# A change to a kernel

A Trainium2 kernel in raw Bass. Each change is traced through the code before it is run; then its result is given, and at the end why.

## The inputs

From the reference program:

~~~python
D_MODEL = 1024
BATCH = 1
SEQ = 512
DEPTH = 2
GRID_W = 64
CTX_LEN = 256
HEAD_DIM = 64
GROUP_W = D_MODEL // 4
A_HEADS = GROUP_W // HEAD_DIM
A_KV = A_HEADS // 2
B_HEADS = GROUP_W // HEAD_DIM
B_KV = B_HEADS // 2
F_CH = 64
F_GROUPS = GROUP_W // F_CH
R_HEADS = GROUP_W // HEAD_DIM
MIX_W = 4 * GROUP_W
Q_BLOCK = 128
WINDOW = 128
RET_CHUNK = 128
ROPE_THETA = 10000.0
FF_DIM = -(-8 * D_MODEL // (3 * 256)) * 256
ALPHA = (2.0 * DEPTH) ** 0.25
BETA = (8.0 * DEPTH) ** -0.25
NORM_EPS = 1e-6
NEG_INF = -1e30
F32 = jnp.float32
SPLITS = (A_HEADS * HEAD_DIM, A_KV * HEAD_DIM, A_KV * HEAD_DIM,
          B_HEADS * HEAD_DIM, B_KV * HEAD_DIM, B_KV * HEAD_DIM,
          F_GROUPS * F_CH,
          GROUP_W, GROUP_W, GROUP_W, GROUP_W)
SPLIT_IDX = tuple(int(i) for i in np.cumsum(SPLITS)[:-1])
IN_W = sum(SPLITS)
kernel_name = 'hybrid_parallel_group_dit_block'
_drawn_inputs = setup_inputs
def setup_inputs(seed: int = 0) -> dict:
    key = jax.random.key(seed)
    ks = jax.random.split(key, 20)
    D = D_MODEL
    def nrm(k, shape, s):
        return jax.random.normal(k, shape, F32) * s
    gamma0 = 1.0 - 2.0 ** (-5.0 - jnp.arange(R_HEADS, dtype=F32))
    decay_logit = jnp.log(gamma0 / (1.0 - gamma0))
    return {
        'x': nrm(ks[0], (BATCH, SEQ, D), 1.0),
        'c': nrm(ks[1], (BATCH, D), 1.0),
        'ctx': nrm(ks[2], (BATCH, CTX_LEN, D), 1.0),
        'c_ctx': nrm(ks[3], (D,), 1.0),
        'w_mod': nrm(ks[4], (DEPTH, D, 6 * D), 0.5 * D ** -0.5),
        'b_mod': nrm(ks[5], (DEPTH, 6 * D), 0.02),
        'w_in': nrm(ks[6], (DEPTH, D, IN_W), D ** -0.5),
        'a_q_norm': 1.0 + nrm(ks[7], (DEPTH, HEAD_DIM), 0.02),
        'a_k_norm': 1.0 + nrm(ks[8], (DEPTH, HEAD_DIM), 0.02),
        'b_sink': nrm(ks[9], (DEPTH, B_HEADS), 0.5),
        'f_mix': nrm(ks[10], (DEPTH, F_GROUPS, F_CH, F_CH), F_CH ** -0.5),
        'r_decay': decay_logit[None, None, :] + nrm(ks[11], (DEPTH, 2, R_HEADS), 0.05),
        'r_gn_w': 1.0 + nrm(ks[12], (DEPTH, GROUP_W), 0.02),
        'w_out': nrm(ks[13], (DEPTH, MIX_W, D), BETA * MIX_W ** -0.5),
        'ln1_w': 1.0 + nrm(ks[14], (DEPTH, D), 0.02),
        'ln1_b': nrm(ks[15], (DEPTH, D), 0.02),
        'w_gate_up': nrm(ks[16], (DEPTH, D, 2 * FF_DIM), D ** -0.5),
        'w_down': nrm(ks[17], (DEPTH, FF_DIM, D), BETA * FF_DIM ** -0.5),
        'ln2_w': 1.0 + nrm(ks[18], (DEPTH, D), 0.02),
        'ln2_b': nrm(ks[19], (DEPTH, D), 0.02),
    }
def setup_inputs(seed=0):
    import zlib
    import numpy as np
    out = dict(_drawn_inputs(seed))
    spreads = {}
    factors = {'ctx': 3.921,
     'c_ctx': 2.954,
     'b_mod': 5.306,
     'a_q_norm': 33.922,
     'a_k_norm': 29.09,
     'b_sink': 25.64,
     'r_gn_w': 51.831}
    for name, (base, spread) in spreads.items():
        noise = np.random.default_rng([zlib.crc32(name.encode()), seed]).standard_normal(out[name].shape)
        drawn = base * np.exp(spread * noise) if base else spread * noise
        out[name] = __import__('jax').numpy.asarray(drawn.astype(out[name].dtype))
    for name, factor in factors.items():
        out[name] = (out[name] * factor).astype(out[name].dtype)
    return out
~~~

## The kernel

This version passes the check below. Parts that the changes do not touch are left out, as marked.

~~~python
from contextlib import ExitStack
import numpy as np
import concourse.bass as bass
from concourse import mybir
ALU = mybir.AluOpType
ACT = mybir.ActivationFunctionType
F32 = mybir.dt.float32
R32 = mybir.dt.float32r
AX = mybir.AxisListType.X
P = 128
D = 1024
DEPTH = 2
CTX, SEQ = 256, 512
TOK = CTX + SEQ
NT = TOK // P
# ... lines 16 to 19 left out
HALF = FC // 2
KC = D // P
# ... lines 22 to 24 left out
NEG = -1e30
RING = 8
LAT = list(range(CT, NT))
ALL = list(range(NT))
SEGMENTS = {"win": [4] * 9, "modB": [0] * 8, "modG": [0] * 4, "wout": [4] * 4,
            "gu0": [4] * HALF, "dn0": [4, 4, 3] * 2, "gu1": [4] * HALF, "dn1": [4, 4, 3] * 2}
# ... lines 31 to 36 stand in the diff
        order.append((l, "win"))
        if l == 0:
# ... lines 39 to 53 stand in the diff
            (0, 1): [(1, "modA", 2), (1, "modA", 3)] + [(1, "modB", i) for i in range(4)]
                    + [(1, "modG", i) for i in range(2)],
            (1, 0): [(1, "modC", 0), (1, "modC", 1)], (1, 1): []}
def streams_of(item):
    return 2 if item[0] < DEPTH - 1 or item[1] == "modA" else 1
def ffn_plan():
    when, unit = {}, 0
    for half, items in FFN_MODS.items():
        total = sum(4 * 2 * streams_of(item) for item in items)
        spent, when[half] = 0, [[] for _ in range(HALF)]
        for n, item in enumerate(items):
            for part in range(4):
                when[half][spent * (HALF - 2) // total].append((unit, n, item, part))
# ... lines 67 to 69 left out
FFN_WHEN = ffn_plan()
# ... lines 71 to 102 left out
def build(nc, x, c, ctx_in, c_ctx, w_mod, b_mod, w_in, a_q_norm, a_k_norm, b_sink, f_mix, r_decay,
# ... lines 104 to 106 left out
    with stack:
        base = (nc.sbuf_base + 63) // 64 * 64
        at = [base]
        def place(name, shape, dt=F32, offset=None):
            size = int(np.prod(shape[1:])) * 4
            if offset is None:
                offset = at[0]
                at[0] += (size + 31) // 32 * 32
            return nc.alloc_sbuf_tensor_at(name, shape, dt, offset=offset)
        X = place("resid", [P, NT, D])
        act_hi = place("act_hi", [P, KC, TOK], R32)
        HI_END = at[0]
        act_lo = place("act_lo", [P, KC, TOK], R32)
# ... lines 120 to 123 left out
        stage = place("stage", [P, 2, 2048])
        ring_hi = place("ring_hi", [P, RING, 512], R32)
        ring_lo = place("ring_lo", [P, RING, 512], R32)
        PR = at[0]
# ... lines 128 to 130 left out
        qk_attn = {"A": place("qk_A", [P, 3, TOK], offset=PR), "B": place("qk_B", [P, 3, TOK], offset=PR + 12288)}
        v_attn = {"A": place("v_A", [P, NT, P], offset=PR + 9216), "B": place("v_B", [P, NT, P], offset=PR + 21504)}
        q_ret = place("q_ret", [P, 2, TOK], offset=PR + 24576)
        k_ret = place("k_ret", [P, 2, TOK], offset=PR + 30720)
        v_ret = place("v_ret", [P, NT, 256], offset=PR + 36864)
        gate_ret = place("gate_ret", [P, 2, TOK], offset=PR + 43008)
        u_four = place("u_four", [P, 2, TOK], offset=PR + 49152)
        post = place("post", [P, 2, 512], offset=PR + 55296)
        rope_grid = place("rope_grid", [P, 4, 2, HD], offset=PR + 60160)
        pre = place("pre", [P, NT, 512], offset=BR)
# ... lines 141 to 145 left out
        delta = place("delta", [P, 1152], offset=PR + 55296)
        ctx_part = place("ctx_part", [P, 640], offset=PR + 60160)
        strip = [place("strip0", [P, 2, 896], offset=PR + 12288), place("strip1", [P, 2, 896], offset=BR)]
        strip_ctx = [place("strip_ctx0", [P, 2, 640], offset=PR + 19456), place("strip_ctx1", [P, 2, 640], offset=BR + 7168)]
        decayed = place("decayed", [P, 2, 2, 512], offset=PR)
        dft_a = place("dft_a", [P, 3, 2, 512], offset=PR)
        four_ab = place("four_ab", [P, NT, 512], offset=HI_END - 12288)
        chan = place("chan", [P, 2, P], offset=LO_END - 2048)
        mix_bd = place("mix_bd", [P, 2, P], offset=LO_END - 1024)
        o_ret = place("o_ret", [P, 2, TOK], offset=PR + 49152)
        gn_sq = place("gn_sq", [P, TOK], offset=PR + 8192)
# ... lines 157 to 162 stand in the diff
        hs_lo = place("hs_lo", [P, 3, TOK], R32, offset=PR + 49152)
        xn = place("xn", [P, 2, D], offset=PR + 39936)
        hbuf = place("hbuf", [P, 2, D], offset=PR + 48128)
        bc = place("bc", [P, 4, D], offset=BR)
        mod_stage = place("mod_stage", [P, 2, 2, 512], offset=PR + 39936)
        mod_acc_ffn = place("mod_acc_ffn", [P, 3, 2, 512], offset=PR + 48128)
        ident_r = place("ident_r", [P, P], R32)
        ident = ident_r[:, :].bitcast(F32)
        rope_seq = place("rope_seq", [P, 4, 2, HD])
        mask_r = place("mask_r", [P, 2, P], R32)
# ... lines 173 to 175 left out
        st = place("st", [P, NT, 34])
        c_row = place("c_row", [2 * KC, P], offset=PR + 56320)
        b_rows = place("b_rows", [DEPTH * 48, P], offset=PR + 56832)
        xnT = place("xnT", [P, KC, TOK], offset=PR)
        mod_rows = place("mod_rows", [P, 2, 512], offset=PR + 48128)
        start_mod = [place(f"start_mod{i}", [P, 2048], offset=(PR + 24576, LO_END - 12288, BR, BR + 8192)[i]) for i in range(4)]
        b_col = place("b_col", [P, DEPTH * 48])
        ones = place("ones", [P, 1])
        c_silu = place("c_silu", [P, 2, KC])
        c_pairs = place("c_pairs", [P, 2 * KC + 32])
        pick_row = place("pick_row", [P, 2])
        mod_col = place("mod_col", [P, 4, KC, 2])
        ssq = place("ssq", [P, NT, 6])
        rms = place("rms", [P, NT, 6])
# ... lines 190 to 196 left out
        sink_r = place("sink_r", [P, 8], R32)
# ... lines 198 to 205 left out
        ps = stack.enter_context(nc.psum_tensor("ps", [P, 8, 512], F32))
        sems = {}
        def sem(*name):
            key = "_".join(str(n) for n in name)
            if key not in sems:
                sems[key] = stack.enter_context(nc.semaphore(key))
            return sems[key]
        c_in, const_in, ident_in = sem("c_in"), sem("const_in"), sem("ident_in")
        x_in = [sem("x_in", i) for i in range(NT)]
        start_mod_in = [sem("start_mod_in", i) for i in range(4)]
# ... lines 216 to 221 stand in the diff
        fill_read = sem("fill_read")
        ffn_mod_in = [sem("ffn_mod_in", 0), sem("ffn_mod_in", 1)]
        ffn_mod_used = sem("ffn_mod_used")
        c_ready = sem("c_ready")
        N_CONST = 4
        def tiles_of(l):
# ... lines 228 to 231 left out
            return [(0, 384), (384, 384)] if l < DEPTH - 1 else [(CTX, SEQ)]
        def kv_only(l, b, t):
            return l == DEPTH - 1 and b < 2 and t < CT
        def pre_count(l, b, n):
            return sum(len(block_tiles(l, a)) for a in range(b)) + n + 1
        def unit_wait(e, u):
# ... lines 238 to 244 stand in the diff
        COL_NO = {item: n for n, item in enumerate([(0, "modA", i) for i in START_BLOCKS] + [(0, "modB", i) for i in range(4)]
                                                   + [(1, "modA", i) for i in range(4)] + [(1, "modB", i) for i in range(4)])}
        def cols_done(l, seg):
            return max(COL_NO[(l, seg, i)] for i in range(4)) + 1
        def col_slots(item):
            l, seg, i = item
# ... lines 251 to 254 left out
        GATE_NO = {(l, seg, i): 4 * l + 2 * s + i for l in range(DEPTH) for s, seg in enumerate(("modG", "modC")) for i in range(2)}
# ... lines 256 to 264 left out
        def acc_wait(e, l, seg, p, n, nt, last_slot):
            if n == nt - 1:
                e.wait_ge(ring_used, last_slot + 1)
            else:
                need(e, seg + "_acc", l, p * (nt - 1) + n + 1)
        def win_last_slot(l, b):
            return SLOT0[(l, "win")] + (8 * b + 7 if b < 4 else 35)
# ... lines 272 to 288 left out
        def hid_slot(p, j):
# ... lines 290 to 293 left out
            return act_hi[:, s, :], act_lo[:, s, :]
        def hid_slot_wait(e, l, p, j):
            n, depth = (p % 2) * HALF + j, 3 if p < 2 else 8
            if n >= depth:
                m = n - depth
                e.wait_ge(ring_used, dn_slot(l, p - p % 2 + m // HALF, m % HALF) + 1)
            elif p >= 2:
                e.wait_ge(ring_used, SLOT0[(l, "gu1")] + 4 * (HALF - 1) + n // 2 + 1)
        def attn_pairs(l):
            pairs = []
            for g in "AB":
# ... lines 305 to 307 left out
                elif ctx:
# ... lines 309 to 311 left out
                for t, b in queries:
                    if t < CT:
                        keys = [0, 1]
                    elif g == "A":
                        keys = ALL
                    else:
                        keys = [0, 1] + [k for k in (t - 1, t, t + 1) if CT <= k < NT]
                    pairs.append((g, t, b, keys))
# ... lines 320 to 324 left out
        def chunks_to(l, i, which=(0, 1, 2)):
            return sum(c in which for pair in attn_pairs(l)[:i] for c in range(chunks(pair)))
        def attn_columns(l):
            return {4 * n + 6: item for n, item in enumerate(FILL[:4])} if l == 0 else {}
# ... lines 329 to 344 left out
        def ffn_sum_chunk(half, n):
            last = max(f for f in range(HALF) for _, m, _, part in FFN_WHEN[half][f] if m == n and part == 3)
# ... lines 347 to 360 left out
        def signals(name, l):
# ... lines 362 to 369 left out
            return {
                "win_acc": sum(blocks) - 4, "gate_silu": 2 * len(token_parts(l)), "wout_acc": 2 * (nt - 1), "dn_acc": 4 * (nt - 1),
                "pre_ready": sum(blocks), "post_ready": sum(blocks), "qk_T": sum(blocks),
                "qk_read": sum(blocks), "ssq_ready": NT, "squares": NT, "rms_sd": NT, "qkw_in": 32 if l == 0 else 48, "qkw_set": 1, "sink_set": 1,
# ... lines 374 to 382 left out
                "hid_hi": 4 * HALF, "hid_split": 4 * HALF, "wout_read": 2 * nt, "dn_read": 4 * nt,
            }[name]
        def need(e, name, l, n):
            before = NORMS[:NORMS.index(l)] if isinstance(l, tuple) else range(l)
            e.wait_ge(sem(name), n + sum(signals(name, k) for k in before))
        block = stack.enter_context(nc.Block())
        @block.sync
        def _(sp):
            def send(u, src):
                if u >= 2:
                    unit_release_wait(sp, u - 2)
                sp.dma_start(stage[:, u % 2, 0:src[1]].rearrange(src[2], **src[3]), src[0]).then_inc(unit_in[u % 2], 16)
# ... lines 395 to 397 left out
            def send_paired(u, w):
                unit_release_wait(sp, u - 2)
                src = w.rearrange("(g a b d) c -> a d g b c", g=2, a=2, b=2)
                for a in range(2):
                    for g in range(2):
                        dst = stage[a * HD:(a + 1) * HD, u % 2, g * 1024:(g + 1) * 1024].rearrange("p (b c) -> p b c", b=2)
# ... lines 404 to 419 left out
            sp.dma_start(c_row[0:KC, :], c[0].rearrange("(k p) -> k p", p=P)).then_inc(c_in, 16)
            sp.dma_start(c_row[KC:2 * KC, :], c_ctx.rearrange("(k p) -> k p", p=P)).then_inc(c_in, 16)
# ... lines 422 to 440 left out
            for l, seg in ORDER:
                u0 = UNIT0[(l, seg)]
# ... lines 443 to 446 left out
                    for i in range(2):
                        gate_bias(l + 1, "modG", i)
                if seg in MOD_BLOCKS:
                    for i, b in enumerate(MOD_BLOCKS[seg]):
                        if seg == "modG":
                            gate_bias(l, seg, i)
# ... lines 453 to 459 stand in the diff
                            send(u0 + i, rows(w_in[l], 0, 8, 2048, 256))
                elif seg == "wout":
                    for i in range(4):
                        if i % 2:
                            send(u0 + i, rows(w_out[l], 4, 4, (i // 2) * 512, 512))
                        else:
                            send_paired(u0 + i, w_out[l, 0:512, (i // 2) * 512:(i // 2 + 1) * 512])
                elif seg[:2] == "gu":
                    f0 = HALF * int(seg[2])
                    dst = [stage[:, q, :].rearrange("p (k g c) -> p k g c", k=KC, g=2) for q in range(2)]
                    def send_gu(e, f):
                        for h in range(2):
                            sp.dma_start(dst[(u0 + e) % 2][:, :, h, :], gu_src(l, h, f)).then_inc(unit_in[(u0 + e) % 2], 16)
                    for f in range(HALF):
                        unit_release_wait(sp, u0 + f - 2)
                        send_gu(f, f0 + f)
                else:
                    f0 = HALF * int(seg[2])
                    for i in range(6):
                        k0 = f0 + 4 * (i % 3)
                        send(u0 + i, rows(w_down[l], k0, SEGMENTS[seg][i], (i // 3) * 512, 512))
            for n, t in enumerate(LAT):
# ... lines 482 to 485 left out
        def _(pool):
            def split(g, par, j, n_hi):
                nc.gpsimd.tensor_scalar(ring_hi[:, g % RING, :], stage[:, par, j * 512:(j + 1) * 512], 1.0, 0.0,
                                        ALU.mult, ALU.add).then_inc(w_hi, 1)
                pool.wait_ge(w_hi, n_hi)
                nc.gpsimd.tensor_tensor(ring_lo[:, g % RING, :], stage[:, par, j * 512:(j + 1) * 512],
                                        ring_hi[:, g % RING, :].bitcast(F32), ALU.subtract).then_inc(w_ready, 1)
            def attention(l):
                for i, (g, t, b, keys) in enumerate(attn_pairs(l)):
                    need(pool, "den_ready", l, i + 1)
                    n = len(keys) * P
                    for a in range(2):
                        m = 2 * (i % 2) + a
                        nc.gpsimd.tensor_scalar(probs_slot(2 * i + a)[:, 0:n], probs_slot(2 * i + a)[:, 0:n], rden[:, m:m + 1], 0.0,
                                                ALU.mult, ALU.add).then_inc(sem("scaled"), 1)
            for l, seg in ORDER:
                u0, g0 = UNIT0[(l, seg)], SLOT0[(l, seg)]
                if seg == "wout":
# ... lines 504 to 511 stand in the diff
                        split(g0, u0 % 2, j, g0 + 1)
                        g0 += 1
                    u0 += 1
        @block.tensor
        def _(pe):
            def product(o, a_hi, a_lo, b_hi, b_lo, first, last):
                nc.tensor.matmul(o, a_hi, b_hi, start=first, stop=False)
                nc.tensor.matmul(o, a_hi, b_lo, start=False, stop=False)
                return nc.tensor.matmul(o, a_lo, b_hi, start=False, stop=last)
# ... lines 521 to 536 left out
            def start_transposes(n):
# ... lines 538 to 541 left out
                for k in range(KC):
# ... lines 543 to 552 left out
            def fill_rows(half):
# ... lines 554 to 556 left out
                for k in range(KC):
                    j = k % 4
                    mm = nc.tensor.matmul(ps[32 * j:32 * j + 32, 7, 256:512], c_pairs[:, 2 * k:2 * k + 32],
                                          stage[:, u % 2, k * 256:(k + 1) * 256], start=(k < 4), stop=(k >= 4),
# ... lines 561 to 586 left out
            def transposes(key, n):
# ... lines 588 to 593 left out
                for k in range(KC):
# ... lines 595 to 597 left out
            def project(l):
                g = SLOT0[(l, "win")]
# ... lines 600 to 606 left out
                    for k in range(2 if kv_only(l, b, t) else 0, nc_):
                        src = post[:, tp[0] % 2, k * P:(k + 1) * P]
                        mm = nc.tensor.transpose(ps[:, 6 + tp[0] % 2, k * P:(k + 1) * P], src, ident[:, :])
                    mm.then_inc(sem("qk_T"), 1)
                    tp[0] += 1
                if l > 0:
# ... lines 613 to 626 stand in the diff
                for b in range(1 if l else 0, 4):
                    tiles = block_tiles(l, b)
                    for j in range(8):
                        pe.wait_ge(w_ready, g + 1)
                        for n, t in enumerate(tiles):
                            if b == 0:
                                if n == 0:
                                    pe.wait_ge(sem("start_lo"), j + 1)
                            elif j == 0:
# ... lines 636 to 642 left out
                            mm = product(ps[:, t, w], act_hi[:, j, s], act_lo[:, j, s],
                                         ring_hi[:, g % RING, w], ring_lo[:, g % RING, w], j == 0, j == KC - 1)
                            if n == len(tiles) - 1:
                                mm.then_inc(ring_used, 1)
                            elif j == KC - 1:
                                mm.then_inc(sem("win_acc"), 1)
# ... lines 649 to 659 left out
                for j in range(4):
                    pe.wait_ge(w_ready, g + 1)
                    for q in range(2):
                        k = 2 * j + q
                        for c in range(2):
                            w = slice(q * 256 + c * P, q * 256 + (c + 1) * P)
                            for r, (c0, width) in enumerate(token_parts(l)):
# ... lines 667 to 669 left out
                                mm = product(ps[:, 2 * c + r, 0:width], ring_hi[:, g % RING, w], ring_lo[:, g % RING, w],
                                             act_hi[:, k, s], act_lo[:, k, s], k == 0, k == KC - 1)
                        if q:
                            mm.then_inc(ring_used, 1)
# ... lines 674 to 676 left out
            def attention(l):
# ... lines 678 to 683 left out
                def scores(i):
# ... lines 685 to 693 left out
                    for k in keys:
                        if runs and runs[-1][1] + runs[-1][2] == k and (col // 512 == runs[-1][0] // 512):
                            runs[-1][2] += 1
                        else:
                            runs.append([col, k, 1])
                        col += P
                    last = [None, None]
                    for c0, k0, m in runs:
# ... lines 702 to 707 left out
                        for a in range(2):
                            for j, (kk, which) in enumerate(masks):
# ... lines 710 to 728 left out
                def values(i):
# ... lines 730 to 741 left out
                    for j, k in enumerate(keys):
# ... lines 743 to 770 left out
            def fourier(l):
# ... lines 772 to 779 left out
                for n, t in enumerate(tiles):
# ... lines 781 to 820 left out
            def retention(l):
# ... lines 822 to 833 left out
                def values(i):
# ... lines 835 to 839 left out
                    for a in range(2):
                        h = 2 * c + a
                        mm = nc.tensor.matmul(ps[half[a], (4 if lat else 5) + 2 * c, 0:n], v_ret[:, s, h * HD:(h + 1) * HD],
                                              decayed[:, i % 2, a, 0:n], start=(s == 0), stop=(s == (NT if lat else CT) - 1),
# ... lines 844 to 854 left out
            def mix_out(l):
# ... lines 856 to 862 left out
                for j in range(8):
                    pe.wait_ge(w_ready, g + 1)
# ... lines 865 to 868 left out
                    for n, t in enumerate(tiles):
                        s = slice(t * P, (t + 1) * P)
                        mm = product(ps[:, t, :], act_hi[:, j, s], act_lo[:, j, s], ring_hi[:, g % RING, :],
                                     ring_lo[:, g % RING, :], j == 0, j == 7)
                        if n == nt - 1:
                            mm.then_inc(ring_used, 1)
                        elif j == 7:
# ... lines 876 to 879 left out
                    elif j == 2:
                        spread(l, 1)
                    elif j == 4:
                        need(pe, "gn_sd_ready", l, 2)
                        mod_gates(l, "modG", 6)
                last_pass(l, key, tiles, "wout", 1, g, 8, lambda j, s: (act_hi[:, j, s], act_lo[:, j, s]), None)
            def last_pass(l, key, tiles, seg, p, g, m, left, ready):
                nt = len(tiles)
                for n, t in enumerate(tiles):
# ... lines 889 to 891 left out
                    for j in range(8):
                        if n == 0:
                            pe.wait_ge(w_ready, g + j + 1)
# ... lines 895 to 897 left out
                        mm = product(ps[:, t, :], a_hi, a_lo, ring_hi[:, (g + j) % RING, :],
                                     ring_lo[:, (g + j) % RING, :], j == 0 and m == 8, j == 7)
                        if n == nt - 1:
                            mm.then_inc(ring_used, 1)
                        elif j == 7:
# ... lines 903 to 905 left out
            def gate_up(l, fh):
                lo_col, width, parts = (0, 384, 2) if l < DEPTH - 1 else (CTX, 512, 1)
                seg = f"gu{fh}"
                g0 = SLOT0[(l, seg)]
                f0 = fh * HALF
                def chunk(g, f):
                    if f >= 2:
                        need(pe, "hid_ready", l, f0 + f - 1)
                    elif f == 1:
                        need(pe, "dn_read", l, 2 * len(tiles_of(l)))
                    for n, item in enumerate(FFN_MODS[(l, fh)]):
# ... lines 917 to 919 left out
                    for j in range(4):
                        pe.wait_ge(w_ready, g + j + 1)
                        for q in range(2):
                            k = 2 * j + q
                            for gu in range(2):
                                w = slice(q * 256 + gu * P, q * 256 + (gu + 1) * P)
                                wh, wl = ring_hi[:, (g + j) % RING, w], ring_lo[:, (g + j) % RING, w]
                                for r in range(parts):
# ... lines 928 to 932 left out
                                    mm = product(o, wh, wl, act_hi[:, k, s], act_lo[:, k, s], k == 0, k == 7)
                        mm.then_inc(ring_used, 1)
                def part(f, r, last):
                    for gu in range(2):
                        o, s = part_place(l, f, gu, r)
                        for j in range(4):
                            g = g0 + 4 * f + j
                            pe.wait_ge(w_ready, g + 1)
                            for k in (2 * j, 2 * j + 1):
                                w = slice(k % 2 * 256 + gu * P, k % 2 * 256 + (gu + 1) * P)
                                mm = product(o, ring_hi[:, g % RING, w], ring_lo[:, g % RING, w], act_hi[:, k, s], act_lo[:, k, s],
                                             k == 0, k == 7)
                            if last and gu:
                                mm.then_inc(ring_used, 1)
                if fh == 0:
# ... lines 948 to 953 left out
                    for f, r in steps:
# ... lines 955 to 957 left out
                        part(f, r, r == n_parts - 1)
# ... lines 959 to 962 left out
                for f in range(0 if fh else 2, HALF):
                    chunk(g0 + 4 * f, f)
            def down(l, fh):
# ... lines 966 to 968 left out
                def sums():
                    for n, item in enumerate(FFN_MODS[(l, fh)]):
# ... lines 971 to 973 left out
                def piece(p, j, t):
# ... lines 975 to 977 left out
                    return product(ps[:, t, :], a_hi[:, s], a_lo[:, s], ring_hi[:, g % RING, :], ring_lo[:, g % RING, :],
                                   j == 0, j == HALF - 1)
                def arrived(p, j):
                    pe.wait_ge(w_ready, seg_slot[p] + j + 1)
                    need(pe, "hid_split", l, p * HALF + j + 1)
                for dh in range(2):
                    p = 2 * fh + dh
                    by_tile = 0 if dh == 0 else 3 if fh else 2
                    if dh == 0:
# ... lines 987 to 992 left out
                        if not late:
                            mm.then_inc(ring_used, 1)
# ... lines 995 to 998 left out
                        if late:
                            mm.then_inc(ring_used, 1)
                    else:
                        for n, t in enumerate(tiles):
                            need(pe, "dn_read", l, (p - 1) * nt + n + 1)
                            for j in range(by_tile):
# ... lines 1005 to 1007 left out
                                if n == nt - 1:
                                    mm.then_inc(ring_used, 1)
                    for j in range(max(by_tile, 1), 3 if p == 3 else HALF):
# ... lines 1011 to 1014 left out
                        for n, t in enumerate(tiles):
                            mm = piece(p, j, t)
                            if n == nt - 1:
                                mm.then_inc(ring_used, 1)
                            elif j == HALF - 1:
                                mm.then_inc(sem("dn_acc"), 1)
                    if p == 3:
                        last_pass(l, (l, 2), tiles, "dn", 3, dn_slot(l, 3, 3), 11,
                                  lambda j, s: tuple(h[:, s] for h in hid_slot(3, 3 + j)),
                                  lambda j: need(pe, "hid_split", l, 3 * HALF + 3 + j + 1))
            pe.wait_ge(sem("start_set"), 1)
            pe.wait_ge(sem("c_row_ready"), 1)
            nc.tensor.transpose(ps[:, 2, 0:2 * KC], c_row[:, :], ident[0:2 * KC, 0:2 * KC]).then_inc(sem("c_T"), 1)
# ... lines 1028 to 1035 left out
            for n in range(3, NT):
# ... lines 1037 to 1039 left out
            for l in range(DEPTH):
# ... lines 1041 to 1043 left out
                need(pe, "pre_ready", l, pre_count(l, 3, NT - 1))
# ... lines 1045 to 1055 left out
        def _(act):
# ... lines 1057 to 1063 left out
            def mod_gates(l, seg, bank):
                for i, b in enumerate(MOD_BLOCKS[seg]):
# ... lines 1066 to 1070 left out
            def norm_steps(key, tiles):
# ... lines 1072 to 1076 left out
                for step in range(nt + 2):
                    for s, n in ((3, step - 2), (4, step - 2), (2, step - 1), (5, step - 2), (1, step)):
# ... lines 1079 to 1085 left out
                        elif s == 2 and not last:
                            need(act, "var2", key, n + 1)
                            a.activation(st[:, t, 31:32], st[:, t, 30:31], ACT.Sqrt, bias=eps[:, :]).then_inc(sem("sd2"), 1)
                        elif s == 3 and not last:
# ... lines 1090 to 1094 left out
                        elif s == 4 and not last:
# ... lines 1096 to 1098 left out
                            for k in range(4 if shared_modulation(key, n) else 0, KC):
# ... lines 1100 to 1103 left out
                        elif s == 5 and not last:
# ... lines 1105 to 1107 left out
                            a.activation(act_hi[:, :, t * P:(t + 1) * P], hbuf[:, n % 2, :].rearrange("p (k t) -> p k t", k=KC),
                                         ACT.Copy).then_inc(sem("h_hi"), 1)
            def project(l):
                tp = [0]
                def read_T(b, n, t):
# ... lines 1113 to 1117 left out
                    elif b == 0:
                        ins = a.activation(qk_attn["A"][:, :, s], src[:, 0:3, :], ACT.Copy)
                    elif b == 1:
                        a.activation(qk_attn["B"][:, 0:2, s], src[:, 0:2, :], ACT.Copy)
                        ins = a.activation(qk_attn["B"][:, 2:3, s], src[:, 2:3, :], ACT.Copy, scale=0.125)
                    elif b == 2:
# ... lines 1124 to 1129 left out
                for b in range(4):
                    if 0 < b < 4:
                        if b == 1:
                            for n, t in enumerate(ALL):
                                need(act, "ssq_ready", l, n + 1)
                                h0 = 4 if kv_only(l, 0, t) else 0
                                a.activation(rms[:, t, h0:], ssq[:, t, h0:], ACT.Sqrt, bias=eps[:, :], scale=1.0 / HD).then_inc(sem("rms_sd"), 1)
                        for n, t in enumerate(block_tiles(l, b - 1)):
# ... lines 1138 to 1144 stand in the diff
                        if 0 < b < 4:
                            need(act, "post_ready", l, pre_count(l, b - 1, len(block_tiles(l, b - 1)) - 1))
                        acc = ps[:, t, :]
                        if b < 2:
                            a.activation(v_attn["AB"[b]][:, t, :], acc[:, 384:512], ACT.Copy)
                            w = slice(256 if kv_only(l, b, t) else 0, 384)
                            ins = a.activation(pre[:, t, w], acc[:, w], ACT.Copy)
                        elif b == 2:
# ... lines 1153 to 1157 left out
                    if b == 0:
                        for n, t in enumerate(tiles):
# ... lines 1160 to 1164 left out
                for n, t in enumerate(block_tiles(l, 3)):
# ... lines 1166 to 1168 left out
                act.wait_ge(ring_used, win_last_slot(l, 4) + 1)
                for r, (c0, width) in enumerate(token_parts(l)):
                    for c in range(2):
                        a.activation(gate_ret[:, c, c0:c0 + width], ps[:, 2 * c + r, 0:width], ACT.Silu).then_inc(sem("gate_silu"), 1)
            def attention(l):
                pairs = attn_pairs(l)
                total = len(pairs)
                def probabilities(i, a_head):
# ... lines 1177 to 1184 left out
                    elif i >= 2:
# ... lines 1186 to 1199 left out
                def out_hi(i):
# ... lines 1201 to 1207 left out
                    a.activation(act_hi[:, 2 * "AB".index(g) + b, t * P:(t + 1) * P], ps[:, 7, 0:P], ACT.Copy).then_inc(sem("o_hi"), 1)
# ... lines 1209 to 1239 left out
            def fourier(l):
# ... lines 1241 to 1246 left out
                for n, t in enumerate(tiles):
# ... lines 1248 to 1265 left out
                for n in range(4 if need_ctx else 2):
                    ch = n % 2
                    if need_ctx and n < 2:
                        a.activation(act_hi[:, 4 + ch, 0:CTX], ps[:, 5, ch * 256:(ch + 1) * 256], ACT.Copy).then_inc(sem("four_hi"), 1)
                    else:
                        a.activation(act_hi[:, 4 + ch, CTX:TOK], ps[:, 6 + ch, :], ACT.Copy).then_inc(sem("four_hi"), 1)
            def group_norm(l):
# ... lines 1273 to 1294 left out
                def out_hi(c):
                    need(act, "y_ready", l, c + 1)
                    a.activation(act_hi[:, 6 + c, live], gn_x[:, live], ACT.Copy).then_inc(sem("y_hi"), 1)
# ... lines 1298 to 1320 left out
            def gate_half(l, fh):
                width, parts = (384, 2) if l < DEPTH - 1 else (512, 1)
                lo_col = 0 if l < DEPTH - 1 else CTX
                g0 = SLOT0[(l, f"gu{fh}")]
                def chunk(f, done, free):
                    e = f % 2
                    act.wait_ge(ring_used, done)
# ... lines 1328 to 1332 left out
                units = [(f, *unit) for f in range(HALF) for unit in FFN_WHEN[(l, fh)][f]]
                def load_mods(done):
                    for n, (_, u, _, (ml, seg, i), part) in enumerate(units):
                        if (units[n - 2][0] if n >= 2 else -1) != done:
# ... lines 1337 to 1340 left out
                        src = w_mod[ml, part * 2 * P:(part * 2 + 2) * P, b * 512:(b + 1) * 512]
                        act.dma_start(mod_stage[:, u % 2, :, :], src.rearrange("(k p) c -> p k c", p=P)).then_inc(ffn_mod_in[u % 2], 16)
                if fh == 1:
                    act.wait_ge(ring_used, g0)
                load_mods(-1)
                for f in range(HALF):
# ... lines 1347 to 1351 left out
                    chunk(f, g0 + 4 * f + 4, fh * HALF + f - 1 if f >= 2 else None)
# ... lines 1353 to 1359 left out
            for n, t in enumerate(LAT):
# ... lines 1361 to 1365 left out
            a.activation(c_pairs[:, 0:2 * KC].rearrange("p (k s) -> p k s", s=2), ps[:, 2, 0:2 * KC].rearrange("p (s k) -> p k s", s=2),
                         ACT.Copy)
            a.activation(c_silu[:, :, :], ps[:, 2, 0:2 * KC].rearrange("p (s k) -> p s k", s=2), ACT.Copy).then_inc(c_ready, 1)
# ... lines 1369 to 1373 left out
            def modulate(k):
# ... lines 1375 to 1379 left out
                a.activation(act_hi[:, k, :], xnT[:, k, :], ACT.Copy).then_inc(sem("start_hi"), 1)
            act.wait_ge(sem("start_set"), 1)
            for step in range(NT + 2):
                for n in (step, step - 1, step - 2):
                    if not 0 <= n < NT:
# ... lines 1385 to 1389 left out
                    elif n == step - 1:
# ... lines 1391 to 1402 left out
            act.wait_ge(sem("start_raw_a"), NT)
            act.wait_ge(sem("start_raw_d"), NT)
# ... lines 1405 to 1410 left out
            for k in range(4, KC):
# ... lines 1412 to 1417 left out
            for l in range(DEPTH):
# ... lines 1419 to 1422 left out
                need(act, "post_ready", l, pre_count(l, 3, NT - 1))
# ... lines 1424 to 1443 left out
        def _(dve):
# ... lines 1445 to 1455 left out
            def low(dst, src, high):
                return v.tensor_tensor(dst, src, high.bitcast(F32), ALU.subtract)
            def residual(l, seg, p, n, t, nt, last_slot, half, fresh):
# ... lines 1459 to 1463 left out
                link(v.tensor_tensor(y, y, bc[:, 0 if t >= CT else 1, cols], ALU.mult))
                if fresh:
                    ins = v.scalar_tensor_tensor(X[:, t, cols], X[:, t, cols], ALPHA, y, ALU.mult, ALU.add)
                else:
                    ins = v.tensor_tensor(X[:, t, cols], X[:, t, cols], y, ALU.add)
# ... lines 1469 to 1473 left out
            def norm_steps(key, tiles, first):
# ... lines 1475 to 1478 left out
                def low_part(n):
                    if not last and 0 <= n < len(tiles):
                        need(dve, "h_hi", key, n + 1)
                        c = slice(tiles[n] * P, (tiles[n] + 1) * P)
                        done(low(act_lo[:, :, c], hbuf[:, n % 2, :].rearrange("p (k t) -> p k t", k=KC), act_hi[:, :, c]), "low_ready")
                def modulate_half(n):
# ... lines 1485 to 1490 left out
                    for k in range(4):
                        ins = v.tensor_scalar(hbuf[:, n % 2, k * P:(k + 1) * P], ps[:, 6, k * P:(k + 1) * P],
                                              mod_col[:, 2 * which + 1, k, stream:stream + 1],
                                              mod_col[:, 2 * which, k, stream:stream + 1], ALU.mult, ALU.add)
                    done(ins, "h_half")
                for step in range(len(tiles) + 3):
                    for s in (2, 1, 0):
# ... lines 1498 to 1507 left out
                        elif s == 1:
                            if first:
# ... lines 1510 to 1513 left out
                                link(v.scalar_tensor_tensor(X[:, t, :], X[:, t, :], st[:, t, 12:13], bc[:, 2, :],
                                                            ALU.subtract, ALU.mult))
# ... lines 1516 to 1539 left out
            def project(l):
# ... lines 1541 to 1545 left out
                def rotate(dst, src, heads, grid, t):
                    table = (rope_grid if grid else rope_seq)[:, t - CT, :, :]
                    s3 = src.rearrange("p (h d) -> p h d", d=HD)
                    axes, part = (2, 16) if grid else (1, 32)
# ... lines 1550 to 1646 left out
            def attention(l):
# ... lines 1648 to 1668 left out
                def out_low(i):
# ... lines 1670 to 1672 left out
                    low(act_lo[:, ch, c], ps[:, 7, 0:P], act_hi[:, ch, c]).then_inc(sem("o_lo"), 1)
                dve.wait_ge(ring_used, win_last_slot(l, 4) + 1)
# ... lines 1675 to 1718 left out
            def retention(l):
# ... lines 1720 to 1722 left out
                def decays(i):
# ... lines 1724 to 1727 left out
                    for a in range(2):
# ... lines 1729 to 1734 left out
                        v.tensor_tensor(decayed[:, i % 2, a, 0:n], ps[:, 2 * (i % 2) + a, 0:n], d,
                                        ALU.mult).then_inc(sem("decayed_ready"), 1)
# ... lines 1737 to 1880 left out
def kernel(**inputs):
# ... lines 1882 to 1887 left out
    for name in _INS:
        a = _np.ascontiguousarray(inputs[name])
        arrays[f"in_{name}_dram"] = a
        args.append(nc.dram_tensor(f"in_{name}_dram", a.shape, _mybir.dt.from_np(a.dtype), kind="ExternalInput").ap())
    for i, (shape, dtype) in enumerate(_OUTS):
        dt = _mybir.dt.from_np(_np.dtype(dtype))
        args.append(nc.dram_tensor(f"out_{i}_dram", shape, dt, kind="ExternalOutput").ap())
# ... lines 1895 to 1898 left out
~~~

## The check

Each version is built for the chip and then run in the instruction-level simulator with its race detector on. The run must end, and the outputs must be finite and agree with the reference within bounds. A version can fail by a data race, a semaphore race, a deadlock, NaN or inf, wrong values, a read of memory that it has not written, or a refusal by the build. The simulator fills memory that was never written with NaN and refuses most reads of bytes that still belong to an earlier tile.

## Change 1, to the kernel above

~~~diff
--- before.py
+++ after.py
@@ -31,6 +31,8 @@
 MOD_BLOCKS = {"modA": [0, 1, 2, 3], "modB": [6, 7, 8, 9], "modG": [4, 5], "modC": [10, 11]}
 START_BLOCKS = [0, 2, 1, 3]
 START_TILES = LAT + list(range(CT))
+def segment(key):
+    return [-4] * 2 + [4] * 7 if key == (1, "win") else SEGMENTS[key[1]]
 def plan():
     order = []
     for l in range(DEPTH):
@@ -39,15 +41,16 @@
             order += [(l, "modB"), (l, "modG")]
         order += [(l, s) for s in ("wout", "gu0", "dn0", "gu1", "dn1")]
     unit0, slot0, units = {}, {}, []
-    slots = mods = 0
+    slots = mods = own = 0
     sent = [0, 0]
     for key in order:
-        unit0[key], slot0[key] = len(units), slots
-        for i, n in enumerate(SEGMENTS[key[1]]):
-            slots += n
+        unit0[key], slot0[key] = len(units), slots - (8 if key == (1, "win") else 0)
+        for i, n in enumerate(segment(key)):
+            slots += max(n, 0)
             mods += n == 0
+            own += max(-n, 0)
             sent[len(units) % 2] += 4 if key[1] == "wout" and i % 2 == 0 else 2 if key[1][:2] == "gu" else 1
-            units.append((key, n, slots, mods, sent[len(units) % 2]))
+            units.append((key, n, own if n < 0 else slots, mods, sent[len(units) % 2]))
     return order, unit0, slot0, units
 ORDER, UNIT0, SLOT0, UNITS = plan()
 FFN_MODS = {(0, 0): [(1, "modA", 0), (0, "modC", 0), (1, "modA", 1), (0, "modC", 1)],
@@ -157,6 +160,9 @@
         gn_sd = place("gn_sd", [P, TOK], offset=PR + 55296)
         gn_x = place("gn_x", [P, TOK], offset=BR + 12288)
         centre = place("centre", [P, 2, P], offset=BR + 15360)
+        own_at = [PR + 12288 + 4096 * e for e in range(6)] + [PR, PR + 4096]
+        own_hi = [place(f"own_hi{e}", [P, 512], R32, offset=own_at[e]) for e in range(8)]
+        own_lo = [place(f"own_lo{e}", [P, 512], R32, offset=own_at[e] + 2048) for e in range(8)]
         hid = place("hid", [P, HALF, TOK], offset=PR)
         silu_g = place("silu_g", [P, 2, TOK], offset=PR + 33792)
         hs_hi = place("hs_hi", [P, 3, TOK], R32, offset=PR + 39936)
@@ -216,6 +222,7 @@
         unit_in = [sem("unit_in", 0), sem("unit_in", 1)]
         bias_row_in = [sem("bias_row_in", 0), sem("bias_row_in", 1)]
         w_hi, w_ready, ring_used, mod_used = sem("w_hi"), sem("w_ready"), sem("ring_used"), sem("mod_used")
+        own_hi_ready, own_ready = sem("own_hi_ready"), sem("own_ready")
         col_out, col_read = sem("col_out"), sem("col_read")
         gate_summed, gate_row_ready, gate_out, gate_read = (sem("gate_summed"), sem("gate_row_ready"), sem("gate_out"),
                                                             sem("gate_read"))
@@ -238,7 +245,9 @@
             e.wait_ge(unit_in[u % 2], 16 * UNITS[u][4])
         def unit_release_wait(e, u):
             _, n, slots, mods, _ = UNITS[u]
-            if n:
+            if n < 0:
+                e.wait_ge(own_ready, slots)
+            elif n:
                 e.wait_ge(w_ready, slots)
             else:
                 e.wait_ge(mod_used, mods)
@@ -453,7 +462,7 @@
                         for h in range(2):
                             send(u0 + 2 * i + h, rows(w_mod[l], 0, 8, b * 512 + h * 256, 256))
                 elif seg == "win":
-                    for i in range(0 if l else 2, len(SEGMENTS[seg])):
+                    for i in range(0 if l else 2, len(segment((l, seg)))):
                         if i < 8:
                             send(u0 + i, rows(w_in[l], 4 * (i % 2), 4, (i // 2) * 512, 512))
                         else:
@@ -504,8 +513,17 @@
                     attention(l)
                 if seg in MOD_BLOCKS:
                     continue
-                for n in SEGMENTS[seg]:
+                for i, n in enumerate(segment((l, seg))):
                     unit_wait(pool, u0)
+                    if n < 0:
+                        need(pool, "hid_split", l - 1, 4 * HALF)
+                        for j in range(-n):
+                            e, part = 4 * i + j, stage[:, u0 % 2, j * 512:(j + 1) * 512]
+                            nc.gpsimd.tensor_scalar(own_hi[e][:, :], part, 1.0, 0.0, ALU.mult, ALU.add).then_inc(own_hi_ready, 1)
+                            pool.wait_ge(own_hi_ready, e + 1)
+                            nc.gpsimd.tensor_tensor(own_lo[e][:, :], part, own_hi[e][:, :].bitcast(F32),
+                                                    ALU.subtract).then_inc(own_ready, 1)
+                        g0 -= n
                     for j in range(n):
                         if g0 >= RING:
                             pool.wait_ge(ring_used, g0 - 7)
@@ -613,14 +631,12 @@
                     for n, t in enumerate(ALL):
                         wait_low(pe, key, n)
                         for j in range(8):
-                            pe.wait_ge(w_ready, g + j + 1)
+                            pe.wait_ge(own_ready, j + 1)
                             s, w = slice(t * P, (t + 1) * P), slice(256 if kv_only(l, 0, t) else 0, 512)
-                            mm = product(ps[:, t, w], act_hi[:, j, s], act_lo[:, j, s],
-                                         ring_hi[:, (g + j) % RING, w], ring_lo[:, (g + j) % RING, w], j == 0, j == KC - 1)
-                            if n == NT - 1:
-                                mm.then_inc(ring_used, 1)
-                            elif j == KC - 1:
-                                mm.then_inc(sem("win_acc"), 1)
+                            mm = product(ps[:, t, w], act_hi[:, j, s], act_lo[:, j, s], own_hi[j][:, w], own_lo[j][:, w],
+                                         j == 0, j == KC - 1)
+                            if j == KC - 1:
+                                mm.then_inc(sem("own_used") if n == NT - 1 else sem("win_acc"), 1)
                             if (n, j) in ((0, 4), (0, 7), (2, 4)):
                                 transposes(key, {(0, 4): 3, (0, 7): 4, (2, 4): 5}[n, j])
                     g += 8
@@ -1138,7 +1154,9 @@
                             read_T(b - 1, n, t)
                     tiles = block_tiles(l, b)
                     for n, t in enumerate(tiles):
-                        if n == len(tiles) - 1:
+                        if n == len(tiles) - 1 and b == 0 and l > 0:
+                            act.wait_ge(sem("own_used"), 1)
+                        elif n == len(tiles) - 1:
                             act.wait_ge(ring_used, win_last_slot(l, b) + 1)
                         else:
                             need(act, "win_acc", l, sum(len(block_tiles(l, q)) - 1 for q in range(b)) + n + 1)
~~~

### Trace

1. The hunks in order.
- `segment(key)`: gives `[-4]*2 + [4]*7` for (1,"win") and `SEGMENTS` otherwise.
- `plan()`: adds the counter `own`, lowers `slot0[(1,"win")]` by 8, and stores `own` in the third field of negative units.
- Buffers: `own_hi0..7` and `own_lo0..7`, [P,512] R32, 2048 bytes each, at fixed offsets over PR.
- Semaphores: `own_hi_ready`, `own_ready`, and by name `own_used`.
- `unit_release_wait`: gains a branch for n < 0.
- SP: the loop length now comes from `segment`.
- Pool: an own-buffer split for negative units.
- PE: layer 1 block 0 reads own buffers, with no `ring_used` increments there.
- ACT: the last-tile wait of block 0 in layer 1 becomes `own_used`.

2. Slot numbering. Let S be the slot total before (1,"win"). `slot0` is S-8. The two negative units add 0 to `slots` and 4 and 8 to `own`; the seven others take `slots` to S+28. PE starts at `g = SLOT0` = S-8, and `g += 8` gives S for block 1. Pool starts `g0` at S-8 and `g0 -= n` adds 4 twice, reaching S. `win_last_slot(1,1)` is S-8+15 = S+7, the last slot of block 1. `win_last_slot(1,4)` is S-8+35 = S+27, the last gate slot. The three counts agree.

3. Pool's counter inside `split`. `split(g0, u0 % 2, j, g0 + 1)` waits for `w_hi` to reach g0+1. The own path increments `own_hi_ready`, not `w_hi`, so at slot S `w_hi` stands at S and the split makes it S+1. `pool.wait_ge(ring_used, g0 - 7)` at S asks for S-7, meaning slot S-8 of dn1 has been consumed. PE's eight removed `ring_used` increments match the eight removed slots. For n = -4, `range(n)` is empty, so the ring loop is skipped.

4. Stage release. Could SP overwrite a stage half too early? Unit u0+2 calls `unit_release_wait` on u0, where n = -4, so it waits for `own_ready` >= 4. Those four increments come from the low subtracts, each issued after its high copy was waited on, so all eight stage reads are finished. Unit u0+3 waits for 8. Unit u0+4 falls back to `w_ready` >= S+4. The `sent` totals are unchanged, since a win unit counts 1 whatever its n.

5. Contents of the buffers. Unit 0 sends `rows(w_in[l], 0, 4, 0, 512)` and unit 1 starts at row chunk 4. `e = 4*i + j` gives own 0..3 and 4..7, so own j holds chunk j of columns 0..511. PE multiplies `act_hi[:, j, s]` by `own_hi[j][:, w]`. Slice w is 256..512 for context tiles and 0..512 for the others, inside both the 512 columns and one bank. PE waits `own_ready` >= j+1, and the increment for e=j comes after both of its writes.

6. Operand legality. Pool's two instructions have SBUF operands only, with the same opcodes and dtypes as `split`. The subtract reads what the preceding Pool instruction wrote, and `pool.wait_ge(own_hi_ready, e + 1)` stands between them; the Trainium skill's GPSIMD page asks for a semaphore when partitions of another core are read, and this wait covers more than that. The matmul operands are R32 in SBUF, as in the ring.

7. Bytes of the buffers. own 0..5 cover PR+12288 to PR+36864; own 6 and 7 cover PR to PR+8192. Before them lie `hid` (11·768·4 = 33792 bytes, PR to PR+33792) and the first half of `silu_g` (PR+33792 on). Does anything of layer 0 still use those when Pool writes? Pool waits `need(pool, "hid_split", l - 1, 4 * HALF)`: with l-1 = 0 the sum is empty and the value is 44. PE's own consumer asks for at most 3·11+3+7+1 = 44, so 44 is the final split. Each split needs its high part and the finished `hid`, so the reads of `hid` and `silu_g` should lie behind it; the issuing lines of the hid split are left out.

8. The layer 0 tail running beside Pool. `hs_hi` starts at PR+39936 and `hs_lo` at PR+49152, `xn` at PR+39936, `hbuf` at PR+48128, `mod_stage` at PR+39936, `mod_acc_ffn` at PR+48128. All lie above PR+36864. `bc` is at BR, with its definition left out, but `pre` also sits there beside the PR buffers in use. None of the printed late accesses meets the own range.

9. Writes in layer 1 while PE still reads own buffers. ACT evacuates tile 0 of block 0 once `win_acc` counts it, and PE is then on tile 1. It writes `v_attn["A"]`, 6·128·4 = 3072 bytes at PR+9216 to PR+12288. own 7 low ends at PR+8192 and own 0 starts at PR+12288, so the hole fits exactly. It also writes `pre` at BR.

10. The overlapping ones are `qk_A` (PR to PR+9216), `qk_B`, `v_B`, `q_ret` and `k_ret` (PR+12288 to PR+36864). `read_T` for block 0 runs in ACT's b = 1 iteration, and `v_B` is written in that iteration too. ACT has by then passed `act.wait_ge(sem("own_used"), 1)` on tile 5 of b = 0. PE increments it on the last matmul of n = 5, j = 7; the TensorE page states that matmuls complete in program order, so every own read is over. DVE's project body is largely left out; its printed product there is `post` at PR+55296.

11. `own_used` as a replacement for the PSUM signal. Tiles 0..4 still increment `win_acc` at j = 7, five times, which fits `sum(blocks) - 4`. Tile 5 increments `own_used` once, and ACT then reads bank 5. For l = 0, b = 0 the ring wait with slot 7 remains, and blocks 1 to 3 keep the ring. No other printed wait asks for block 0 of layer 1 through `ring_used`.

12. Does Pool's new wait close a cycle? The 44th split needs PE's dn1 progress, which needs `w_ready` for dn1. Those splits come earlier in Pool's queue, and SP sent their units before it reaches u0+2 of (1,"win"). DVE and ACT need nothing from Pool's layer 1 work to finish those splits. PE reaches block 0 only after layer 0's down pass, so the wait always resolves.

13. Semaphore soundness. `own_ready` and `own_hi_ready` are raised by Pool alone, `own_used` by PE alone, and none is cleared. The new units raise none of `w_hi`, `w_ready` and `ring_used`. The three added names are small growth; the total is not printed.

14. Weighing. Every count, offset and order in the printed lines closes. The riskiest access is Pool writing over `hid` and `silu_g`, closed by the `hid_split` wait at 44; next is ACT's overwrite with `qk_A`, closed by the `own_used` wait. The remaining doubt is in unseen DVE lines and unseen scratch placements. The forecast is that the version passes.

Verdict before the run: it passes the check (chance of passing: 85 in 100).

### Result

The version passed the check. It also gave the right result on a Trainium2 chip.

## Why change 1 passed

A near version failed with a data race:

~~~text
RaceCondition: Single-core race (core 0)
WRITE(ring_hi_56) without proper synchronization with prior op READ(ring_hi_56) which is PE instruction #4925, but this WRITE is only synchronized with PE instructions through #4850.
Prior Instruction I-7820 :  PE Matmult out=[dt.float32@ps_set+1536:[[4096, 128], [1, 512]]] in=[dt.float32r@ring_hi_56_set:[[4096, 128], [1, 512]], dt.float32r@act_lo_51_set+4992:[[6144, 128], [1, 128]]] start_tensor_calc=False stop_tensor_calc=False tile_size=(128, 128) tile_position=(0, 0) 
[cut]
~~~

From that version to this one:

~~~diff
--- before.py
+++ after.py
@@ -524,4 +524,5 @@
                             nc.gpsimd.tensor_tensor(own_lo[e][:, :], part, own_hi[e][:, :].bitcast(F32),
                                                     ALU.subtract).then_inc(own_ready, 1)
+                        g0 -= n
                     for j in range(n):
                         if g0 >= RING:
~~~

The easiest place to break is Pool's slot counter. `plan()` sets `slot0` of (1, "win") to `slots - 8`, because the first two units no longer use the ring. Layer 0 takes 36+16+44+22+44+22 = 184 slots, so Pool starts at `g0` = 176. Two passes of `g0 -= n` with n = -4 bring it to 184. The first ring split then waits `ring_used` >= 177, so slot 176, the previous user of ring buffer 0, has been read.

The near version lacks only that line, and its `g0` stays at 176. 176 and 184 both give buffer 0, so the address is still right, but the wait is only for 169, eight too low. Pool may then overwrite `ring_hi` while PE still multiplies from it.

The message says this: a write to `ring_hi_56` against a PE read, synchronized only through #4850 while the read is #4925. The read has ring offset 0, PSUM offset 1536 (bank 3) and `act_lo` offset 4992 = 6·768+384 (chunk 6, tile 3). That is likely layer 0's last pass, whose first slot is 162+11+3 = 176. The message prints no Pool instruction. In that version `split` would also wait for `w_hi` 177 instead of 185, which the message does not report. The deciding rule comes from the code: a slot may be refilled only after `ring_used` passes its last reader.

The trace in hindsight. The forecast was right. Steps 2 and 3 decided it: Pool at slot S asks `ring_used` for S-7, and `g0 -= n` reaches S; with S = 184 these are 177 and 184.

Step 9 is false in "so the hole fits exactly": the gap from PR+8192 to PR+12288 is 4096 bytes, and `v_attn["A"]` takes 3072, from PR+9216. Nothing overlaps.

Step 10 is false in "its printed product there is `post`": no printed DVE line writes `post`.

Step 7 rests on left-out hid split lines, step 8 on the unprinted value of BR, and step 10 on DVE's unseen body. The pass settles those doubts for the simulator's race detector; the chip run gave the right result.

To carry over. When some units stop using a ring and a segment's starting slot is moved back, check that the producer's counter still advances over the skipped slots: an offset equal to the ring size keeps the addresses right while it weakens the reuse wait.
